# A change to a kernel

A Trainium2 kernel in raw Bass. Each change is traced through the code before it is run; then its result is given, and at the end why.

## The inputs

From the reference program:

~~~python
D_MODEL = 1024
BATCH = 1
SEQ = 512
DEPTH = 1
DEC_BATCH = 1
DEC_SEQ = 1024
PAST_LEN = 128
ATT_HEADS = 4
ATT_QK_DIM = 64
ATT_V_DIM = 2 * ATT_QK_DIM
ATT_WIDTH = ATT_HEADS * ATT_V_DIM
Q_BLOCK = 128
HG_HEADS = 4
HG_K = 128
HG_V = 128
HG_WIDTH = HG_HEADS * HG_V
HG_CHUNK = 64
MIX_WIDTH = ATT_WIDTH + HG_WIDTH
IN_SPLITS = (ATT_HEADS * 2 * ATT_QK_DIM, ATT_HEADS * 2 * ATT_QK_DIM, ATT_WIDTH,
             HG_HEADS * HG_K, HG_HEADS * HG_K, HG_HEADS * HG_K, HG_WIDTH, HG_WIDTH)
IN_WIDTH = sum(IN_SPLITS)
N_EXPERTS = 16
EC_CAPACITY = 2
EXPERT_FF = 1024
EPS = 1e-6
kernel_name = 'hybrid_diffattn_hgrn2_ec_encoder'
_drawn_inputs = setup_inputs
def setup_inputs(seed: int = 0) -> dict:
    key = jax.random.key(seed)
    ks = jax.random.split(key, 20)
    nrm = jax.random.normal
    f32 = jnp.float32
    return {
        'x_prompt': nrm(ks[0], (BATCH, SEQ, D_MODEL), f32),
        'x_sample': nrm(ks[1], (DEC_BATCH, DEC_SEQ, D_MODEL), f32),
        'norm_mix_g': 1.0 + 0.02 * nrm(ks[2], (DEPTH, D_MODEL), f32),
        'w_in': nrm(ks[3], (DEPTH, D_MODEL, IN_WIDTH), f32) * D_MODEL ** -0.5,
        'lambda_q1': 0.1 * nrm(ks[4], (DEPTH, ATT_QK_DIM), f32),
        'lambda_k1': 0.1 * nrm(ks[5], (DEPTH, ATT_QK_DIM), f32),
        'lambda_q2': 0.1 * nrm(ks[6], (DEPTH, ATT_QK_DIM), f32),
        'lambda_k2': 0.1 * nrm(ks[7], (DEPTH, ATT_QK_DIM), f32),
        'diff_subln_g': 1.0 + 0.02 * nrm(ks[8], (DEPTH, ATT_V_DIM), f32),
        'hgrn_lb': 0.5 * nrm(ks[9], (DEPTH, 2, HG_HEADS * HG_K), f32),
        'hgrn_norm_g': 1.0 + 0.02 * nrm(ks[10], (DEPTH, HG_V), f32),
        'w_out': nrm(ks[11], (DEPTH, MIX_WIDTH, D_MODEL), f32) * MIX_WIDTH ** -0.5,
        'norm_ffn_g': 1.0 + 0.02 * nrm(ks[12], (DEPTH, D_MODEL), f32),
        'w_router': nrm(ks[13], (DEPTH, D_MODEL, N_EXPERTS), f32) * D_MODEL ** -0.5,
        'w_gate': nrm(ks[14], (DEPTH, N_EXPERTS, D_MODEL, EXPERT_FF), f32) * D_MODEL ** -0.5,
        'w_up': nrm(ks[15], (DEPTH, N_EXPERTS, D_MODEL, EXPERT_FF), f32) * D_MODEL ** -0.5,
        'w_down': nrm(ks[16], (DEPTH, N_EXPERTS, EXPERT_FF, D_MODEL), f32) * EXPERT_FF ** -0.5,
        'final_norm_g': 1.0 + 0.02 * nrm(ks[17], (D_MODEL,), f32),
    }
def setup_inputs(seed=0):
    import zlib
    import numpy as np
    out = dict(_drawn_inputs(seed))
    spreads = {}
    factors = {'lambda_k1': 3.092,
     'lambda_q2': 3.058,
     'diff_subln_g': 4.29,
     'hgrn_norm_g': 4.728,
     'norm_ffn_g': 4.133,
     'final_norm_g': 2.872}
    for name, (base, spread) in spreads.items():
        noise = np.random.default_rng([zlib.crc32(name.encode()), seed]).standard_normal(out[name].shape)
        drawn = base * np.exp(spread * noise) if base else spread * noise
        out[name] = __import__('jax').numpy.asarray(drawn.astype(out[name].dtype))
    for name, factor in factors.items():
        out[name] = (out[name] * factor).astype(out[name].dtype)
    return out
~~~

## The kernel

This version passes the check below. Parts that the changes do not touch are left out, as marked.

~~~python
from contextlib import ExitStack, contextmanager
import numpy as np
import concourse.bass as bass
from concourse import mybir
F32 = mybir.dt.float32
F32R = mybir.dt.float32r
I32 = mybir.dt.int32
U32 = mybir.dt.uint32
ALU = mybir.AluOpType
ACT = mybir.ActivationFunctionType
AX_X = mybir.AxisListType.X
P = 128
D = 1024
DT = D // P
BLK = 512
BC = BLK // P
HEADS = 4
QK = 64
T_SAMPLE, T_PROMPT = 1024, 512
N_TOK = T_SAMPLE + T_PROMPT
# ... lines 21 to 23 left out
EXPERTS = 16
FF = 1024
FT = FF // P
CAP_SAMPLE, CAP_PROMPT = 2 * T_SAMPLE // EXPERTS, 2 * T_PROMPT // EXPERTS
SLOTS = CAP_PROMPT + CAP_SAMPLE
EPS = 1e-6
LAM_INIT = 0.2
TOP = 8
CHOICES = 3 * CAP_SAMPLE // TOP
CHOICES_BEFORE = {"attention": (10, 16), "out": 28}
PROMPT_ROW = 32
# ... lines 35 to 50 left out
class Signal:
    def __init__(self, sem, per, ahead=True):
        self.sem, self.per = sem, per
        self.start = per if ahead else 0
    def at(self, i, k):
        return i * self.per + (self.start + k + 1)
    def last(self, i):
        return self.at(i, self.per - 1)
# ... lines 59 to 63 left out
        _, signal, k = self.uses[n - 1]
        return signal.sem, signal.at(i if n else i - 1, k)
@contextmanager
def semaphores(nc, prefix):
    made = []
    def sem(name):
        made.append(nc.alloc_semaphore(f"{prefix}_{name}"))
        return made[-1]
# ... lines 72 to 83 left out
        self.sem, self.table, self.shares, self.index = sem, table, shares, index
# ... lines 85 to 99 left out
def build(nc, x_s, x_p, g_mix, w_in, lq1, lk1, lq2, lk2, subln, lb_cols, hg_norm, w_out, g_ffn,
          w_router, w_gate, w_up, w_down, g_final, masks_in, dist_in, ident_in, out_p, out_s):
    h2_dram = nc.dram_tensor("h2_rows", (N_TOK, D), F32, kind="Internal").ap()
    y_dram = nc.dram_tensor("y_rows", (N_TOK, D), F32, kind="Internal").ap()
    with ExitStack() as whole:
        keep = lambda name, shape, dt=F32: whole.enter_context(nc.sbuf_tensor(name, shape, dt))
        psum = whole.enter_context(nc.psum_tensor("psum", [P, 8 * BLK], F32))
        banks = [psum[:, b * BLK:(b + 1) * BLK] for b in range(8)]
        ident = keep("ident", [P, P])
        aff = keep("aff", [48, T_SAMPLE])
        shares, index = keep("shares", [48, P]), keep("index", [48, P], U32)
# ... lines 111 to 146 left out
        sem = c.enter_context(semaphores(nc, "k"))
# ... lines 148 to 202 left out
def mixer_memory(nc, ctx):
    m = Memory()
    sb = lambda name, shape, dt=F32: ctx.enter_context(nc.sbuf_tensor(name, shape, dt))
    T = T_SAMPLE
# ... lines 207 to 216 left out
    m.w_hi = sb("w_hi", [P, 2, HALF, P], F32R)
    m.w_lo = sb("w_lo", [P, 2, HALF, P], F32R)
    m.small = sb("small", [P, 8, 16])
    return m
def stage_memory(nc, ctx, m, stage):
    sb = lambda name, shape: ctx.enter_context(nc.sbuf_tensor(f"{stage}_{name}", shape, F32))
    T = T_SAMPLE
# ... lines 224 to 228 left out
    m.at = sb("at", [P, T // P, P])
# ... lines 230 to 232 left out
def attention_memory(nc, ctx, m, stage):
    sb = lambda name, shape, dt=F32: ctx.enter_context(nc.sbuf_tensor(f"{stage}_{name}", shape, dt))
    T = T_SAMPLE
# ... lines 236 to 243 left out
        sem = c.enter_context(semaphores(nc, f"n{g}"))
# ... lines 245 to 330 left out
        self.hi = Signal(sem("w_hi"), self.units)
        self.lo = Signal(sem("w_lo"), self.units)
# ... lines 333 to 380 left out
        steps = [("unit", u, b, part)]
# ... lines 382 to 426 left out
def hgrn(nc, g, T, w_in, masks_in, consts, banks, mem, chosen):
    NT, NB = T // P, T // BLK
    ident, slope_cols, lb, one_minus_lb, neg_lam, att_g, hg_g, carried, minus_half = consts
    with ExitStack() as c:
        sem = c.enter_context(semaphores(nc, f"h{g}"))
        X, FAR, TURN = banks[0:4], banks[4], banks[5]
        V, Q, FF_, FB, G = range(5)
# ... lines 434 to 509 left out
        with nc.Block() as block:
# ... lines 511 to 522 left out
            def _(pe):
                start_signals(pe, [proj.summed, v_turned, *level_read, k_turned, added, o_summed, o_turned])
                def body(step, i, j):
# ... lines 526 to 536 left out
                    elif kind == "level":
# ... lines 538 to 540 left out
                        for d in range(2):
# ... lines 542 to 567 left out
                            mm.then_inc(level_read[d].sem, 1)
                    elif kind == "k_rows":
# ... lines 570 to 573 left out
                        for n in range(BC):
                            at = b * BLK + n * P
                            mm = pe.transpose(bank[:, n * P:(n + 1) * P], mem.k[d][:, at:at + P], ident[:])
                        mm.then_inc(k_turned.sem, 1)
                    elif kind == "state":
                        d, b = step[1:]
                        bank, uses = X[ds_bank(d, b)], x_uses[ds_bank(d, b)]
# ... lines 581 to 583 left out
                        for n in range(BC):
                            mm = pe.matmul(bank[:, n * P:(n + 1) * P], mem.k_rows[:, b * BC + n, :],
                                           mem.v[:, b * BC + n, :], start=True, stop=True)
                        mm.then_inc(added.sem, 1)
                    elif kind == "o":
# ... lines 589 to 596 left out
                        for n in range(BC):
                            w = b * BC + n
                            parts = [(mem.at[:, w, :], mem.v[:, w, :])]
# ... lines 600 to 603 left out
                            for m, (a, r) in enumerate(parts):
                                mm = pe.matmul(o_bank(b)[:, n * P:(n + 1) * P], a, r, start=(m == 0),
                                               stop=(m == len(parts) - 1))
                        mm.then_inc(o_summed.sem, 1)
                    elif kind == "mix":
# ... lines 609 to 611 left out
                        for n in range(BC):
                            mm = pe.transpose(TURN[:, n * P:(n + 1) * P], mem.normed[:, n, :], ident[:])
                        mm.then_inc(o_turned.sem, 1)
                run_heads(pe, body, *stages)
            @block.scalar
            def _(act):
                start_signals(act, [proj.hi, proj.land_act, q_taken, v_rows, far_placed, k_rows, squared])
                taken = {V: v_turned, Q: q_taken, FF_: gates, FB: gates, G: gate_taken}
                def body(step, i, j):
# ... lines 621 to 630 left out
                    elif kind == "start":
                        act.wait_ge(o_summed.sem, o_summed.last(i - 1))
                        act.wait_ge(proj.land_dve.sem, proj.land_dve.at(i, NB - 1))
                        for d in range(2):
                            act.copy(mem.q[d][:, 0:T], mem.land[Q][:, 0:T]).then_inc(q_taken.sem, 1)
                    elif kind == "v_rows":
# ... lines 637 to 639 left out
                        act.copy(mem.v[:, b * BC:(b + 1) * BC, :], chunked(TURN)).then_inc(v_rows.sem, 1)
                    elif kind == "diag":
# ... lines 642 to 651 left out
                        act.copy(at[64:128, :, 0:64], far[64:128, :, 32:96]).then_inc(far_placed.sem, 1)
                    elif kind == "k_rows":
# ... lines 654 to 656 left out
                        act.copy(mem.k_rows[:, b * BC:(b + 1) * BC, :], chunked(X[kt_bank(d, b)])).then_inc(k_rows.sem, 1)
# ... lines 658 to 668 left out
            def _(dve):
# ... lines 670 to 687 left out
                def body(step, i, j):
# ... lines 689 to 730 left out
                    elif kind == "state":
# ... lines 732 to 735 left out
                        for n in (range(BC) if d == 0 else reversed(range(BC))):
                            w = b * BC + n
                            event, to = (w, w + 1) if d == 0 else (NT - 1 - w, w - 1)
                            if event == NT - 1:
                                continue
                            if event == 0:
                                dve.tensor_copy(mem.state[d][:, to, :], add[:, n * P:(n + 1) * P]).then_inc(state[d].sem, 1)
# ... lines 743 to 770 left out
            def _(pool):
# ... lines 772 to 803 left out
def attention(nc, g, T, w_in, dist_in, consts, banks, mem, chosen):
    NT, NB = T // P, T // BLK
    ident, slope_cols, lb, one_minus_lb, neg_lam, att_g, hg_g, carried, minus_half = consts
    with ExitStack() as c:
        sem = c.enter_context(semaphores(nc, f"a{g}"))
        TURN, OUT = banks[4], banks[5]
        Q, K, V = range(3)
# ... lines 811 to 890 left out
        with nc.Block() as block:
            @block.sync
            def _(sp):
# ... lines 894 to 903 left out
            def _(pe):
                start_signals(pe, [proj.summed, v_turned, scored, w_turned, summed, o_turned])
                def body(step, i, j):
# ... lines 907 to 909 left out
                    elif kind == "v_rows":
# ... lines 911 to 913 left out
                        for n in range(BC):
                            at = b * BLK + n * P
                            mm = pe.transpose(TURN[:, n * P:(n + 1) * P], mem.land[V][:, at:at + P], ident[:])
                        mm.then_inc(v_turned.sem, 1)
                    elif kind == "scores":
# ... lines 919 to 921 left out
                        for b, bank in enumerate(score_banks(t, m)):
                            keys = k_both[m][:, b * BLK:(b + 1) * BLK]
                            pe.matmul(bank[:], q_hi[m][:, t * P:(t + 1) * P], keys, start=True, stop=False)
                            mm = pe.matmul(bank[:], q_lo[m][:, t * P:(t + 1) * P], keys, start=False, stop=True)
                        mm.then_inc(scored.sem, 1)
                    elif kind == "turn":
# ... lines 928 to 930 left out
                        for n in range(BC):
                            at = b * BLK + n * P
                            mm = pe.transpose(TURN[:, n * P:(n + 1) * P], weights[t % 2][:, at:at + P], ident[:])
                        mm.then_inc(w_turned.sem, 1)
                    elif kind == "out":
# ... lines 936 to 940 left out
                        for n in range(NT):
                            mm = pe.matmul(OUT[:, (t % BC) * P:(t % BC + 1) * P], w_keys[:, n, :], mem.v[:, n, :],
                                           start=(n == 0), stop=(n == NT - 1))
                        mm.then_inc(summed.sem, 1)
                    elif kind == "mix":
# ... lines 946 to 948 left out
                        for n in range(BC):
                            mm = pe.transpose(TURN[:, n * P:(n + 1) * P], mem.normed[:, n, :], ident[:])
                        mm.then_inc(o_turned.sem, 1)
                run_heads(pe, body, *stages)
            @block.scalar
            def _(act):
                start_signals(act, [proj.hi, proj.land_act, k_first, q_first, v_rows, exped, w_rows, squared])
                def body(step, i, j):
# ... lines 957 to 959 left out
                    elif kind == "land":
# ... lines 961 to 965 left out
                        for b in range(NB):
                            act.wait_ge(proj.summed.sem, proj.summed.at(j, (2 * n + 1) * NB + b))
                            to, of = mem.land[n][:, b * BLK:(b + 1) * BLK], proj.banks[proj.bank_of(n, b)]
                            act.copy(to, of).then_inc(proj.land_act.sem, 1)
                    elif kind == "v_rows":
# ... lines 971 to 973 left out
                        act.copy(mem.v[:, b * BC:(b + 1) * BC, :], chunked(TURN)).then_inc(v_rows.sem, 1)
                    elif kind == "take":
                        act.wait_ge(proj.land_act.sem, proj.land_act.at(j, NB * K + NB - 1))
                        act.wait_ge(scored.sem, scored.last(j - 1))
                        for m in range(2):
                            act.copy(k_both[m][rows_of(m), 0:T], mem.land[K][rows_of(m), 0:T]).then_inc(k_first.sem, 1)
                        for m in range(2):
                            for half in range(2):
                                high = act.activation(q_hi[m][rows_of(half), 0:T], mem.land[Q][rows_of(m), 0:T], ACT.Copy,
                                                      scale=slope_cols[rows_of(m), 0, bass.ds(j, 1)])
                            high.then_inc(q_first.sem, 1)
# ... lines 985 to 991 left out
                    elif kind == "turn":
# ... lines 993 to 995 left out
                        act.copy(w_keys[:, b * BC:(b + 1) * BC, :], chunked(TURN)).then_inc(w_rows.sem, 1)
# ... lines 997 to 1006 left out
            def _(dve):
                carry = Carrier(dve, carried[0], minus_half)
                start_signals(dve, [proj.lo, slopes, taken, biased, ratio, weighed, scales, rescaled, normed, mixed])
                def body(step, i, j):
# ... lines 1011 to 1015 left out
                    elif kind == "take":
                        dve.wait_ge(dist_ready, 16)
                        dve.wait_ge(scored.sem, scored.last(j - 1))
                        for m in range(2):
                            dve.wait_ge(k_first.sem, k_first.at(j, m))
                            made = dve.tensor_tensor(k_both[m][rows_of(1 - m), 0:T], mem.land[K][rows_of(m), 0:T],
                                                    k_both[m][rows_of(m), 0:T].bitcast(F32), ALU.subtract)
                        made.then_inc(taken.sem, 1)
                        for m in range(2):
                            dve.wait_ge(q_first.sem, q_first.at(j, m))
                            for half in range(2):
                                made = dve.scalar_tensor_tensor(q_lo[m][rows_of(half), 0:T], mem.land[Q][rows_of(m), 0:T],
                                                               slope_cols[rows_of(m), 0, bass.ds(j, 1)],
                                                               q_hi[m][rows_of(m), 0:T].bitcast(F32), ALU.mult, ALU.subtract)
                        made.then_inc(taken.sem, 1)
                        dve.tensor_copy(slope_now, slope_cols[:, 1, bass.ds(j, 1)]).then_inc(slopes.sem, 1)
# ... lines 1032 to 1080 left out
                    elif kind == "mix":
                        b = step[1]
                        dve.wait_ge(o_turned.sem, o_turned.at(i, b))
                        out = mem.mixT[:, bass.ds(i, 1), b * BLK:(b + 1) * BLK]
# ... lines 1085 to 1087 left out
            def _(pool):
# ... lines 1089 to 1097 left out
def project_out(nc, g, T, x, row, w_out, g_ffn, w_router, consts, banks, mem, aff, h2_dram, y_dram,
                chosen):
    NT = T // P
    ident, minus_half = consts[0], consts[-1]
    with ExitStack() as c:
        sem = c.enter_context(semaphores(nc, f"o{g}"))
# ... lines 1104 to 1106 left out
        w_hi, w_lo = sem("w_hi"), sem("w_lo")
# ... lines 1108 to 1116 left out
        router = mem.masks[:].rearrange("p a b -> p (a b)")[:, 0:DT * EXPERTS].rearrange("p (n e) -> p n e", e=EXPERTS)
# ... lines 1118 to 1120 left out
        rows = aff[0:16, :] if row == 0 else aff[PROMPT_ROW:PROMPT_ROW + 16, :]
        chunked = lambda bank: bank[:].rearrange("p (n c) -> p n c", c=P)
        with nc.Block() as block:
            @block.sync
            def _(sp):
                for k in range(DT):
# ... lines 1127 to 1129 left out
                    if k >= 4:
                        sp.wait_ge(w_lo, k - 3)
                    sp.dma_start(raw[k % 4][:], w_out[0, k * P:(k + 1) * P, :]).then_inc(w_in[k % 4], 16)
                for t in range(NT + 1):
# ... lines 1134 to 1137 left out
                    if t:
# ... lines 1139 to 1142 left out
                        sp.dma_start(h2_dram[at:at + P, :], h2[(t - 1) % 2][:]).then_inc(h_out[(t - 1) % 2], 16)
# ... lines 1144 to 1147 left out
            def _(pe):
                def transposes(t):
                    pe.wait_ge(normed, t + 1)
                    for b in range(2):
                        if t:
                            pe.wait_ge(h_turned, 2 * (t - 1) + b + 1)
                        for n in range(4):
                            at = (4 * b + n) * P
                            mm = pe.transpose(banks[4 + b][:, n * P:(n + 1) * P], h2[t % 2][:, at:at + P], ident[:])
                        mm.then_inc(turned, 1)
                def route(t):
# ... lines 1159 to 1163 left out
                    for n in range(DT):
                        mm = pe.matmul(banks[6][:, 0:EXPERTS], h2T[:, n, :], router[:, n, :], start=(n == 0),
                                       stop=(n == DT - 1))
                    mm.then_inc(logits, 1)
                def turn_shares(t):
# ... lines 1169 to 1171 left out
                    pe.transpose(banks[7][0:EXPERTS, 0:P], a_row, ident[:]).then_inc(shares_turned, 1)
                for t in range(NT + 1):
                    if t < NT:
                        if t >= 2:
                            pe.wait_ge(added, 2 * (t - 1))
                        for half in range(2):
                            u = 2 * t + half
                            pe.wait_ge(m_lo, u + 1)
                            for n in range(HALF):
                                k = half * HALF + n
                                if t == 0:
                                    pe.wait_ge(w_lo, k + 1)
                                for h in range(2):
                                    out = banks[2 * (t % 2) + h][:]
                                    hi, lo = (w[:, k, h * BLK:(h + 1) * BLK] for w in (mem.hT_hi, mem.hT_lo))
                                    pe.matmul(out, mem.w_hi[:, u % 2, n, :], hi, start=(k == 0), stop=False)
                                    pe.matmul(out, mem.w_hi[:, u % 2, n, :], lo, start=False, stop=False)
                                    mm = pe.matmul(out, mem.w_lo[:, u % 2, n, :], hi, start=False, stop=(k == DT - 1))
                            mm.then_inc(m_used, 1)
# ... lines 1191 to 1201 left out
            def _(act):
                def split(u):
# ... lines 1204 to 1206 left out
                    act.copy(mem.w_hi[:, u % 2, :, :], mem.mixT[:, half * HALF:(half + 1) * HALF, t * P:(t + 1) * P]).then_inc(m_hi, 1)
# ... lines 1208 to 1212 left out
                def take_turned(t):
                    for b in range(2):
# ... lines 1215 to 1217 left out
                        act.copy(h2T[:, 4 * b:4 * b + 4, :], chunked(banks[4 + b])).then_inc(h_turned, 1)
# ... lines 1219 to 1224 left out
                def place(t):
                    act.wait_ge(shares_turned, t + 1)
                    act.copy(rows[:, t * P:(t + 1) * P], banks[7][0:EXPERTS, 0:P]).then_inc(placed, 1)
                split(0)
                split(1)
                for k in range(DT):
                    act.wait_ge(w_in[k % 4], 16 * (k // 4 + 1))
                    act.copy(mem.hT_hi[:, k, :], raw[k % 4][:]).then_inc(w_hi, 1)
# ... lines 1233 to 1247 left out
            def _(pool):
# ... lines 1249 to 1252 left out
            def _(dve):
                def split(u):
                    dve.wait_ge(m_hi, u + 1)
                    t, half = divmod(u, 2)
                    dve.tensor_tensor(mem.w_lo[:, u % 2, :, :], mem.mixT[:, half * HALF:(half + 1) * HALF, t * P:(t + 1) * P],
                                      mem.w_hi[:, u % 2, :, :].bitcast(F32), ALU.subtract).then_inc(m_lo, 1)
                def rows_of(t):
# ... lines 1260 to 1264 left out
                    for h in range(2):
                        part = slice(h * BLK, (h + 1) * BLK)
                        dve.tensor_tensor(x1[t % 2][:, part], banks[2 * (t % 2) + h][:], xr[t % 2][:, part],
                                          ALU.add).then_inc(added, 1)
                def norm(t):
                    dve.wait_ge(squared, t + 1)
                    dve.tensor_scalar(ms[:, t:t + 1], ss[:, t:t + 1], 1.0 / D, EPS, ALU.mult, ALU.add).then_inc(mean, 1)
# ... lines 1272 to 1290 left out
                for k in range(DT):
                    dve.wait_ge(w_hi, k + 1)
                    dve.tensor_tensor(mem.hT_lo[:, k, :], raw[k % 4][:], mem.hT_hi[:, k, :].bitcast(F32),
                                      ALU.subtract).then_inc(w_lo, 1)
# ... lines 1295 to 1309 left out
def choose(nc, ctx, ident, banks, aff, shares, index):
    index_cols = ctx.enter_context(nc.sbuf_tensor("index_cols", [P, 2, EXPERTS], I32))
    gate_cols = ctx.enter_context(nc.sbuf_tensor("gate_cols", [P, 2, EXPERTS], F32))
    with ExitStack() as c:
        sem = c.enter_context(semaphores(nc, "c"))
        sb = lambda name, shape, dt=F32: c.enter_context(nc.sbuf_tensor(name, shape, dt))
        index_f = sb("index_f", [48, P])
        filled, found, turned, taken = sem("filled"), sem("found"), sem("turned"), sem("taken")
        prompt = slice(PROMPT_ROW, PROMPT_ROW + EXPERTS)
        rounds = Rounds(found, aff[prompt, 0:T_PROMPT], shares[prompt, :], index[prompt, :])
        steps = 3 * CAP_PROMPT // TOP
        with nc.Block() as block:
            @block.gpsimd
            def _(pool):
                pool.memset(index_f[:], 0.0).then_inc(filled, 1)
            @block.vector
            def _(dve):
                dve.wait_ge(filled, 1)
                for n in range(steps):
                    rounds.step(dve, n)
                dve.wait_ge(found, steps)
# ... lines 1331 to 1336 stand in the diff
                dve.tensor_copy(index_cols[:, 1, :], banks[0][:, 0:EXPERTS]).then_inc(taken, 1)
                dve.tensor_copy(gate_cols[:, 0, :], banks[1][:, PROMPT_ROW:PROMPT_ROW + EXPERTS]).then_inc(taken, 1)
# ... lines 1339 to 1345 stand in the diff
def experts(nc, ctx, w_gate, w_up, w_down, ident, minus_half, psum, banks, index_cols, gate_cols, h2_dram, y_dram):
    RAW, PARTS, PAIRS, UNITS = 8, 4, EXPERTS // 2, 3 * DT
    Q = DT // 2
    with ExitStack() as c:
        sem = c.enter_context(semaphores(nc, "e"))
# ... lines 1351 to 1359 stand in the diff
                  slice(CAP_PROMPT, SLOTS): hid_parts[:, :, CAP_PROMPT + SLOTS:]}
        sample_slots = slice(CAP_PROMPT, SLOTS)
        silu, hid = sb("silu", [P, FT, SLOTS]), sb("hid", [P, FT, SLOTS])
        low_rows = sb("low_rows", [CAP_PROMPT, D])
        result_p, result_s = sb("result_p", [CAP_PROMPT, D]), sb("result_s", [P, D])
        carried_act = sb("carried_act", [P, 1])
# ... lines 1366 to 1371 stand in the diff
        turned = Signal(sem("turned"), 2 * 4)
        x_hi_made, x_lo_made = Signal(sem("x_hi_made"), 2 * 4), Signal(sem("x_lo_made"), 2 * 4)
        gate_first, up_first = Signal(sem("gate_first"), 2 * 4), Signal(sem("up_first"), 2 * 4)
        gate_sum, silued = Signal(sem("gate_sum"), 2 * 4), Signal(sem("silued"), 2 * 4)
# ... lines 1376 to 1383 stand in the diff
            first = (p + {"gate": 0, "up": 1, "down": 0, "turn": 1}[stage]) % 2
            return banks[4 * first:4 * first + 4]
        def pair_of_banks(p, stage, b):
            first = 4 * ((p + {"gate": 0, "up": 1}[stage]) % 2) + 2 * b
            both = psum[:, first * BLK:(first + 2) * BLK].rearrange("p (n c) -> p n c", c=BLK)
            return [both[:, :, part * SLOTS:(part + 1) * SLOTS] for part in range(2)]
        def next_of(i, p):
            return (i, 1) if p == 0 else (i + 1, 0)
        def pair_steps(i, last):
            out = []
            after = {Q - 1: ("gate", 0), Q: ("silu", 0), 2 * Q - 1: ("up", 0), 2 * Q: ("high", 0), 2 * Q + 1: ("low", 0),
                     3 * Q - 1: ("gate", 1), 3 * Q: ("silu", 1), 4 * Q - 1: ("up", 1), 4 * Q: ("high", 1), 4 * Q + 1: ("low", 1)}
            for p in range(2):
                for n in range(UNITS):
                    ahead = n + PARTS - 1
                    if ahead < UNITS:
                        out.append(("split", i, p, ahead))
                    elif not (last and p == 1):
                        out.append(("split", *next_of(i, p), ahead - UNITS))
# ... lines 1403 to 1409 left out
        def run(eng, body):
            body("gather", 0, 0)
            body("turn", 0, 0)
            body("gather", 0, 1)
            for n in range(PARTS - 1):
                body("split", 0, 0, n)
            with eng.Fori(0, PAIRS - 1) as i:
                for step in pair_steps(i, False):
# ... lines 1418 to 1424 stand in the diff
                start_signals(sp, raw_in)
                def loads(i):
                    for p in range(2):
                        e = sp.snap(2 * i + p)
                        for n in range(UNITS):
                            sp.wait_ge(lo.sem, lo.at(i, p * UNITS + n - RAW))
                            s = n % RAW
                            if n < 4 * Q:
                                w, h = (w_gate, w_up)[n // Q % 2], n // (2 * Q)
                                at = (n % Q) * 2 * P
                                src = w[0, bass.ds(e, 1), at:at + 2 * P, h * BLK:(h + 1) * BLK].rearrange("e (a p) f -> p (e a) f", p=P)
                                to = raw[:, s, :].rearrange("p (a f) -> p a f", f=BLK)
                            else:
                                at = (n - 4 * Q) * P
                                src, to = w_down[0, bass.ds(e, 1), at:at + P, :].rearrange("e p f -> p e f"), raw[:, s:s + 1, :]
                            sp.dma_start(to, src).then_inc(raw_in[s].sem, 16)
                with sp.Fori(0, PAIRS) as i:
                    loads(i)
            @block.tensor
            def _(pe):
# ... lines 1445 to 1458 stand in the diff
                        pe.wait_ge(lo.sem, lo.at(i, p * UNITS + n))
                        if n < 4 * Q:
                            stage, h = ("gate", "up")[n // Q % 2], n // (2 * Q)
                            if n == 0:
                                pe.wait_ge(x_lo_made.sem, x_lo_made.at(i, 4 * p + 3))
# ... lines 1464 to 1467 left out
                                pe.wait_ge(gate_sum.sem, gate_sum.at(i, 4 * p + 1))
                            elif n == 3 * Q:
                                pe.wait_ge(up_sum.sem, up_sum.at(i, 4 * p + 1))
                            for a in range(2):
                                k = 2 * (n % Q) + a
# ... lines 1473 to 1481 stand in the diff
                            if k % 2 == 0:
                                pe.wait_ge(hid_lo_made.sem, hid_lo_made.at(i, 4 * p + k // 2))
                            if k == 0:
                                pe.wait_ge(gate_sum.sem, gate_sum.at(i, 4 * p + 3))
                            out = half(p, "down")
                            a, b = hid_hi[sample_slots][:, k, :], hid_lo[:, k, sample_slots]
                            both = hid_both[:, k, :]
                            for h in range(2):
                                u, v = (w[:, s, h * BLK:(h + 1) * BLK] for w in (w_hi, w_lo))
# ... lines 1491 to 1495 left out
                                mm = pe.matmul(out[h][:], both, v, start=False, stop=last)
                        mm.then_inc(used.sem, 1)
                run(pe, body)
            @block.scalar
            def _(act):
                start_signals(act, [hi, x_hi_made, gate_first, up_first, silued, hid_hi_made, scaled_low, scaled_s])
                def body(kind, i, p, n=None):
                    if kind == "split":
                        s = n % RAW
                        act.wait_ge(raw_in[s].sem, raw_in[s].at(i, 16 * (p * (UNITS // RAW) + n // RAW) + 15))
                        act.wait_ge(used.sem, used.at(i, p * UNITS + n - PARTS))
                        act.copy(w_hi[:, n % PARTS, :], raw[:, s, :]).then_inc(hi.sem, 1)
                    elif kind == "turn":
# ... lines 1509 to 1515 stand in the diff
                            e = 4 * p + 2 * n + b
                            act.wait_ge(product.sem, product.at(i, e - 4))
                            act.copy(silu[:, 2 * (e % 4):2 * (e % 4) + 2, :], pair_of_banks(p, "gate", b)[0]).then_inc(gate_first.sem, 1)
                    elif kind == "up":
                        act.wait_ge(used.sem, used.at(i, p * UNITS + (2 * n + 2) * Q - 1))
                        for b in range(2):
                            e = 4 * p + 2 * n + b
                            act.wait_ge(hid_lo_made.sem, hid_lo_made.at(i, e - 4))
                            act.copy(hid[:, 2 * (e % 4):2 * (e % 4) + 2, :], pair_of_banks(p, "up", b)[0]).then_inc(up_first.sem, 1)
# ... lines 1525 to 1529 left out
                    elif kind == "high":
                        act.wait_ge(used.sem, used.at(i, p * UNITS - 1))
                        for e in (4 * p + 2 * n, 4 * p + 2 * n + 1):
                            part = (slice(None), slice(2 * (e % 4), 2 * (e % 4) + 2), slice(None))
                            act.wait_ge(product.sem, product.at(i, e))
                            for slots, to in hid_hi.items():
                                made = act.copy(to[part], hid[part][:, :, slots])
                            made.then_inc(hid_hi_made.sem, 1)
                    elif kind == "result":
                        act.wait_ge(used.sem, used.at(i, p * UNITS + UNITS - 1))
                        act.wait_ge(written.sem, written.at(i, p - 1))
                        act.copy(carried_act[:], minus_half[:, 0:1])
                        for h in range(2):
                            act.activation(low_rows[:, h * BLK:(h + 1) * BLK], half(p, "down")[h][CAP_PROMPT:P, :], ACT.Copy,
                                           scale=gate_cols[CAP_PROMPT:P, 0, bass.ds(2 * i + p, 1)]).then_inc(scaled_low.sem, 1)
                        for h in range(2):
                            act.activation(result_s[:, h * BLK:(h + 1) * BLK], half(p, "down")[2 + h][:], ACT.Copy,
                                           scale=gate_cols[:, 1, bass.ds(2 * i + p, 1)]).then_inc(scaled_s.sem, 1)
                run(act, body)
            @block.vector
            def _(dve):
                start_signals(dve, [lo, x_lo_made, gate_sum, up_sum, product, hid_lo_made, scaled_p])
                def body(kind, i, p, n=None):
                    if kind == "split":
                        dve.wait_ge(hi.sem, hi.at(i, p * UNITS + n))
                        dve.tensor_tensor(w_lo[:, n % PARTS, :], raw[:, n % RAW, :], w_hi[:, n % PARTS, :].bitcast(F32),
                                          ALU.subtract).then_inc(lo.sem, 1)
# ... lines 1557 to 1564 stand in the diff
                            part = silu[:, 2 * (e % 4):2 * (e % 4) + 2, :]
                            second = pair_of_banks(p, "gate", b)[1]
                            dve.wait_ge(gate_first.sem, gate_first.at(i, e))
                            dve.tensor_tensor(part, part, second, ALU.add).then_inc(gate_sum.sem, 1)
                    elif kind == "up":
                        for b in range(2):
                            e = 4 * p + 2 * n + b
                            part = hid[:, 2 * (e % 4):2 * (e % 4) + 2, :]
                            second = pair_of_banks(p, "up", b)[1]
                            dve.wait_ge(up_first.sem, up_first.at(i, e))
                            dve.tensor_tensor(part, part, second, ALU.add).then_inc(up_sum.sem, 1)
                        for b in range(2):
                            e = 4 * p + 2 * n + b
                            part = (slice(None), slice(2 * (e % 4), 2 * (e % 4) + 2), slice(None))
# ... lines 1579 to 1581 left out
                    elif kind == "low":
                        for e in (4 * p + 2 * n, 4 * p + 2 * n + 1):
                            part = (slice(None), slice(2 * (e % 4), 2 * (e % 4) + 2), slice(None))
                            dve.wait_ge(hid_hi_made.sem, hid_hi_made.at(i, e))
                            for slots, high in hid_hi.items():
                                made = dve.tensor_tensor(hid_lo[part][:, :, slots], hid[part][:, :, slots], high[part].bitcast(F32), ALU.subtract)
                            made.then_inc(hid_lo_made.sem, 1)
                    elif kind == "result":
                        for h in range(2):
                            dve.wait_ge(scaled_low.sem, scaled_low.at(i, 2 * p + h))
                            dve.scalar_tensor_tensor(result_p[:, h * BLK:(h + 1) * BLK], half(p, "down")[h][0:CAP_PROMPT, :],
                                                     gate_cols[0:CAP_PROMPT, 0, bass.ds(2 * i + p, 1)],
# ... lines 1594 to 1596 left out
            def _(pool):
                start_signals(pool, [indexed, written])
                carry = Carrier(pool, carried_pool, minus_half)
                def body(kind, i, p, n=None):
                    if kind == "gather":
                        pool.wait_ge(turned.sem, turned.at(i, 4 * p - 1))
                        carry()
# ... lines 1604 to 1614 stand in the diff
                        carry()
                        for rows, index in ((result_p, index_p), (result_s, index_s)):
                            pool.indirect_dma_start(y_dram, bass.IndirectOffsetOnAxis(ap=index[:, p:p + 1], axis=0), rows[:], None,
                                                    compute_op=ALU.add).then_inc(scattered.sem, 16)
                        pool.wait_ge(scattered.sem, scattered.at(i, 32 * p + 31))
# ... lines 1620 to 1630 left out
def finish(nc, g_final, minus_half, y_dram, out_p, out_s):
    NT = N_TOK // P
    SLOTS_Y = 4
    with ExitStack() as c:
        sem = c.enter_context(semaphores(nc, "f"))
        sb = lambda name, shape: c.enter_context(nc.sbuf_tensor(name, shape, F32))
        y, out, junk, g_row = sb("y", [P, SLOTS_Y, D]), sb("out", [P, SLOTS_Y, D]), sb("junk", [P, D]), sb("g_row", [P, D])
# ... lines 1638 to 1640 left out
        with nc.Block() as block:
            @block.sync
            def _(sp):
# ... lines 1644 to 1649 left out
            def _(act):
                def store(t):
                    to = out_s[t * P:(t + 1) * P, :] if t < T_SAMPLE // P else out_p[t * P - T_SAMPLE:(t + 1) * P - T_SAMPLE, :]
                    act.wait_ge(normed, t + 1)
                    act.dma_start(to, out[:, t % SLOTS_Y, :]).then_inc(y_out[t % SLOTS_Y], 16)
# ... lines 1655 to 1666 left out
            def _(pool):
# ... lines 1668 to 1671 left out
            def _(dve):
                dve.wait_ge(g_in, 16)
                for t in range(NT):
                    dve.wait_ge(squared, t + 1)
                    dve.tensor_scalar(ms[:, t:t + 1], ss[:, t:t + 1], 1.0 / D, EPS, ALU.mult, ALU.add).then_inc(mean, 1)
# ... lines 1677 to 1681 left out
def kernel(**inputs):
# ... lines 1683 to 1685 left out
    arrays = {
        "x_s": a["x_sample"].reshape(T_SAMPLE, D), "x_p": a["x_prompt"].reshape(T_PROMPT, D),
# ... lines 1688 to 1692 left out
        "w_router": np.ascontiguousarray(a["w_router"].reshape(DT, P, EXPERTS).transpose(1, 0, 2)),
# ... lines 1694 to 1699 left out
    out_p = nc.dram_tensor("out_prompt", (T_PROMPT, D), F32, kind="ExternalOutput").ap()
    out_s = nc.dram_tensor("out_sample", (T_SAMPLE, D), F32, kind="ExternalOutput").ap()
    build(nc, **args, out_p=out_p, out_s=out_s)
    r = run_bass_kernel_spmd(nc, [{f"in_{n}": v for n, v in arrays.items()}], core_ids=[0]).results[0]
    return r["out_prompt"].reshape(1, T_PROMPT, D), r["out_sample"].reshape(1, T_SAMPLE, D)
~~~

## The check

Each version is built for the chip and then run in the instruction-level simulator with its race detector on. The run must end, and the outputs must be finite and agree with the reference within bounds. A version can fail by a data race, a semaphore race, a deadlock, NaN or inf, wrong values, a read of memory that it has not written, or a refusal by the build. The simulator fills memory that was never written with NaN and refuses most reads of bytes that still belong to an earlier tile. The race detector takes semaphore waits and drains, with what follows from them, as order. Queue order serves between TensorE's matmuls and transposes, except in the row-tile case below; on another engine it does not order a compute instruction's write after an earlier compute instruction's read, whatever the distance. It also counts as data races, when nothing orders them, two engines on one PSUM bank and 32-partition quadrant, reads included; two matmuls from different row tiles of one tiling mode into one bank and quadrant; and two Pool instructions in which different Q7 cores both read or both write the same 16 partitions, the cores being counted from each operand's start partition. A wait on an engine's compute instruction covers its earlier compute instructions. Most reads of SBUF or PSUM bytes last written under another tensor's name are refused, padding included.

## Change 1, to the kernel above

~~~diff
--- before.py
+++ after.py
@@ -1331,6 +1331,7 @@
                 for part in ((slice(0, EXPERTS), slice(None)), (prompt, slice(0, CAP_PROMPT))):
                     dve.tensor_copy(index_f[part], index[part]).then_inc(found, 1)
                 dve.tensor_copy(shares[prompt, CAP_PROMPT:P], shares[prompt, 0:CAP_PROMPT]).then_inc(found, 1)
+                dve.tensor_copy(index_f[prompt, CAP_PROMPT:P], index[prompt, 0:CAP_PROMPT]).then_inc(found, 1)
                 dve.wait_ge(turned, 1)
                 dve.tensor_scalar(index_cols[:, 0, :], banks[0][:, PROMPT_ROW:PROMPT_ROW + EXPERTS],
                                   float(T_SAMPLE), None, ALU.add).then_inc(taken, 1)
@@ -1339,7 +1340,7 @@
                 dve.tensor_copy(gate_cols[:, 1, :], banks[1][:, 0:EXPERTS]).then_inc(taken, 1)
             @block.tensor
             def _(pe):
-                pe.wait_ge(found, steps + 3)
+                pe.wait_ge(found, steps + 4)
                 pe.transpose(banks[0][:, 0:48], index_f[:], ident[0:48, 0:48])
                 pe.transpose(banks[1][:, 0:48], shares[:], ident[0:48, 0:48]).then_inc(turned, 1)
     return index_cols, gate_cols
@@ -1351,9 +1352,9 @@
         sb = lambda name, shape, dt=F32: c.enter_context(nc.sbuf_tensor(name, shape, dt))
         raw = sb("raw", [P, RAW, FF])
         w_hi, w_lo = sb("we_hi", [P, PARTS, FF], F32R), sb("we_lo", [P, PARTS, FF], F32R)
-        rows_p, rows_s = sb("rows_p", [CAP_PROMPT, D]), sb("rows_s", [P, D])
-        x_parts = sb("x_parts", [P, DT, 2, SLOTS], F32R)
-        x_hi, x_lo = (x_parts[:, :, n, :] for n in range(2))
+        rows_p, rows_s = sb("rows_p", [P, D]), sb("rows_s", [P, D])
+        x_parts = [sb(f"x_parts{p}", [P, DT, 2, SLOTS], F32R) for p in range(2)]
+        x_hi, x_lo = ([x[:, :, n, :] for x in x_parts] for n in range(2))
         hid_parts = sb("hid_parts", [P, FT, 2 * SLOTS], F32R)
         hid_both, hid_lo = hid_parts[:, :, 0:2 * CAP_PROMPT], hid_parts[:, :, CAP_PROMPT:CAP_PROMPT + SLOTS]
         hid_hi = {slice(0, CAP_PROMPT): hid_parts[:, :, 0:CAP_PROMPT],
@@ -1366,6 +1367,7 @@
         carried_pool = sb("carried_pool", [P, 6])
         index_p = sb("index_p", [CAP_PROMPT, 2], I32)
         index_s = sb("index_s", [P, 2], I32)
+        index_both = sb("index_both", [P, 1], I32)
         raw_in = [Signal(sem(f"raw_in{s}"), 2 * 16 * UNITS // RAW) for s in range(RAW)]
         hi, lo = Signal(sem("hi"), 2 * UNITS), Signal(sem("lo"), 2 * UNITS)
         used = Signal(sem("used"), 2 * UNITS)
@@ -1376,8 +1378,8 @@
         up_sum, product = Signal(sem("up_sum"), 2 * 4), Signal(sem("product"), 2 * 4)
         hid_hi_made, hid_lo_made = Signal(sem("hid_hi_made"), 2 * 4), Signal(sem("hid_lo_made"), 2 * 4)
         scaled_low, scaled_p, scaled_s = (Signal(sem(s), 2 * 2) for s in ("scaled_low", "scaled_p", "scaled_s"))
-        indexed = Signal(sem("indexed"), 2 * 2)
-        gathered = Signal(sem("gathered"), 2 * 32, ahead=False)
+        indexed = Signal(sem("indexed"), 4 + 2)
+        gathered = Signal(sem("gathered"), 32 + 16, ahead=False)
         scattered = Signal(sem("scattered"), 2 * 32, ahead=False)
         written = Signal(sem("written"), 2)
         def half(p, stage):
@@ -1418,7 +1420,12 @@
                     body(*step)
             for step in pair_steps(PAIRS - 1, True):
                 body(*step)
-        pair_of_tiles = lambda bank: bank[:, 0:2 * SLOTS].rearrange("p (n c) -> p n c", c=SLOTS)
+        TILE = 2 * CAP_PROMPT + CAP_SAMPLE
+        two_tiles = lambda bank: bank[:].rearrange("p (n c) -> p n c", c=TILE)
+        def turned_parts(p, parts, tiles):
+            if p == 0:
+                return [(parts[0][:, tiles, :], slice(CAP_PROMPT, TILE)), (parts[1][:, tiles, 0:CAP_PROMPT], slice(0, CAP_PROMPT))]
+            return [(parts[1][:, tiles, CAP_PROMPT:SLOTS], slice(2 * CAP_PROMPT, TILE))]
         with nc.Block() as block:
             @block.sync
             def _(sp):
@@ -1445,14 +1452,14 @@
                 start_signals(pe, [used, turned])
                 def body(kind, i, p, n=None):
                     if kind == "turn":
-                        pe.wait_ge(gathered.sem, gathered.at(i, 32 * p + 31))
+                        pe.wait_ge(gathered.sem, gathered.at(i, 16 * p + 31))
                         pe.wait_ge(product.sem, product.at(i, 4 * p - 1))
                         for b, bank in enumerate(half((p - 1) % 2, "turn")):
                             for k in range(2):
                                 at = (2 * b + k) * P
-                                pe.transpose(bank[:, k * SLOTS + CAP_PROMPT:(k + 1) * SLOTS], rows_s[:, at:at + P], ident[:])
-                                mm = pe.transpose(bank[:, k * SLOTS:k * SLOTS + CAP_PROMPT], rows_p[:, at:at + P],
-                                                  ident[0:CAP_PROMPT, 0:CAP_PROMPT])
+                                if p == 0:
+                                    pe.transpose(bank[:, k * TILE:k * TILE + 2 * CAP_PROMPT], rows_p[:, at:at + P], ident[:])
+                                mm = pe.transpose(bank[:, k * TILE + 2 * CAP_PROMPT:(k + 1) * TILE], rows_s[:, at:at + P], ident[:])
                             mm.then_inc(turned.sem, 1)
                     elif kind == "unit":
                         s = n % PARTS
@@ -1473,9 +1480,9 @@
                                 for m in range(HALF):
                                     at = slice(a * BLK + m * P, a * BLK + (m + 1) * P)
                                     out = half(p, stage)[m]
-                                    pe.matmul(out[:, 0:2 * SLOTS], w_hi[:, s, at], x_parts[:, k, :, :], start=(k == 0),
+                                    pe.matmul(out[:, 0:2 * SLOTS], w_hi[:, s, at], x_parts[p][:, k, :, :], start=(k == 0),
                                               stop=False, skip_group_check=True)
-                                    mm = pe.matmul(out[:, SLOTS:2 * SLOTS], w_lo[:, s, at], x_hi[:, k, :], start=False,
+                                    mm = pe.matmul(out[:, SLOTS:2 * SLOTS], w_lo[:, s, at], x_hi[p][:, k, :], start=False,
                                                    stop=(k == DT - 1), skip_group_check=True)
                         else:
                             k = n - 4 * Q
@@ -1509,7 +1516,9 @@
                         act.wait_ge(used.sem, used.at(i, p * UNITS - FT - 1))
                         for b, bank in enumerate(half((p - 1) % 2, "turn")):
                             act.wait_ge(turned.sem, turned.at(i, 4 * p + b))
-                            act.copy(x_hi[:, 2 * b:2 * b + 2, :], pair_of_tiles(bank)).then_inc(x_hi_made.sem, 1)
+                            for to, columns in turned_parts(p, x_hi, slice(2 * b, 2 * b + 2)):
+                                made = act.copy(to, two_tiles(bank)[:, :, columns])
+                            made.then_inc(x_hi_made.sem, 1)
                     elif kind == "gate":
                         act.wait_ge(used.sem, used.at(i, p * UNITS + (2 * n + 1) * Q - 1))
                         for b in range(2):
@@ -1557,8 +1566,10 @@
                     elif kind == "turn":
                         for b, bank in enumerate(half((p - 1) % 2, "turn")):
                             dve.wait_ge(x_hi_made.sem, x_hi_made.at(i, 4 * p + b))
-                            dve.tensor_tensor(x_lo[:, 2 * b:2 * b + 2, :], pair_of_tiles(bank),
-                                              x_hi[:, 2 * b:2 * b + 2, :].bitcast(F32), ALU.subtract).then_inc(x_lo_made.sem, 1)
+                            tiles = slice(2 * b, 2 * b + 2)
+                            for (to, columns), (high, _) in zip(turned_parts(p, x_lo, tiles), turned_parts(p, x_hi, tiles)):
+                                made = dve.tensor_tensor(to, two_tiles(bank)[:, :, columns], high.bitcast(F32), ALU.subtract)
+                            made.then_inc(x_lo_made.sem, 1)
                     elif kind == "gate":
                         for b in range(2):
                             e = 4 * p + 2 * n + b
@@ -1604,11 +1615,18 @@
                         e = bass.ds(2 * i + p, 1)
                         pool.tensor_copy(index_p[:, p:p + 1], index_cols[0:CAP_PROMPT, 0, e]).then_inc(indexed.sem, 1)
                         pool.tensor_copy(index_s[:, p:p + 1], index_cols[:, 1, e]).then_inc(indexed.sem, 1)
-                        pool.wait_ge(indexed.sem, indexed.at(i, 2 * p + 1))
+                        if p == 0:
+                            for n, (half_of, second) in enumerate(((slice(0, CAP_PROMPT), 1), (slice(CAP_PROMPT, P), 0))):
+                                if n:
+                                    pool.wait_ge(indexed.sem, indexed.at(i, 2))
+                                pool.tensor_copy(index_both[half_of, :], index_cols[half_of, 0, bass.ds(2 * i + second, 1)]
+                                                 ).then_inc(indexed.sem, 1)
+                        pool.wait_ge(indexed.sem, indexed.at(i, 2 * p + 3))
                         carry()
-                        for rows, index in ((rows_p, index_p), (rows_s, index_s)):
-                            pool.indirect_dma_start(rows[:], None, h2_dram, bass.IndirectOffsetOnAxis(ap=index[:, p:p + 1], axis=0)
-                                                    ).then_inc(gathered.sem, 16)
+                        for rows, index in ((rows_p, index_both[:]), (rows_s, index_s[:, p:p + 1])):
+                            if p == 0 or rows is rows_s:
+                                pool.indirect_dma_start(rows[:], None, h2_dram, bass.IndirectOffsetOnAxis(ap=index, axis=0)
+                                                        ).then_inc(gathered.sem, 16)
                     elif kind == "result":
                         pool.wait_ge(scaled_p.sem, scaled_p.at(i, 2 * p + 1))
                         pool.wait_ge(scaled_s.sem, scaled_s.at(i, 2 * p + 1))
~~~

### Trace

1. The diff, hunk by hunk.
- `choose`, DVE: adds a copy of `index[prompt, 0:64]` into `index_f[prompt, 64:128]`, incrementing `found`.
- `choose`, PE: the wait becomes `steps + 4`.
- `experts`, memory: `rows_p` becomes [128, 1024]; `x_parts` becomes two tensors, with `x_hi` and `x_lo` lists of views; `index_both` [128, 1] I32 is new.
- Signals: `indexed` has 6 per trip, `gathered` 48.
- `TILE` = 256, `two_tiles` and `turned_parts` replace `pair_of_tiles`.
- PE: the `gathered` wait, the transposes into half-bank tiles, and matmuls from `x_parts[p]` and `x_hi[p]`.
- ACT and DVE: one or two operations per bank for `x_hi` and `x_lo`.
- Pool: two index copies at p = 0, new `indexed` waits, and the `rows_p` gather only at p = 0.

2. `choose`. CAP_PROMPT = 64, so `steps` = 24. The DVE increments `found` by 24 from the rounds, 2 from the `part` loop, 1 from shares and 1 from the new copy: 28. PE waits for 28. Is the new source ready? `dve.wait_ge(found, steps)` stands before the existing copies, and the prompt copy reads the same 64 columns. The destination was cleared by Pool under `filled`, which the DVE awaited; the loop writes only columns 0:64 of these rows. Nothing unordered overlaps it.

3. What reaches `index_cols`? Transposing `index_f` gives prompt indices on partitions 0-63 and again on 64-127 of `banks[0][:, 32:48]`. Adding 1024 yields prompt rows of `h2_dram` from 1024 up to at most 1535, inside N_TOK = 1536. All 128 partitions of `index_cols[:, 0, :]` are written.

4. Which expert lands where? The first new copy has `second` = 1: `index_both[0:64]` receives expert 2i+1. The second has `second` = 0: partitions 64-127 receive expert 2i. After transposition, tile columns 0:64 belong to p = 1, 64:128 to p = 0, and 128:256 to the sample rows. At p = 0, `slice(CAP_PROMPT, TILE)` is 64:256, 192 columns into `parts[0]`; columns 0:64 go into `parts[1][..., 0:64]`. At p = 1, columns 128:256 go into `parts[1][..., 64:192]`. The shapes [128,2,192], [128,2,64] and [128,2,128] agree on both sides. Each expert gets its own rows.

5. `indexed` starts at 6, and at(i,k) = 6i + 6 + k + 1. For i = 0 and p = 0, the copies take it to 7, 8, then 9 with the first half. The wait at(0,2) is 9; the second half makes 10; the wait at(0,3) is 10. At p = 1 it reaches 12 and at(0,5) is 12. Trip 3 waits for 27, 28 and 30, and the last trip, i = 7, for 51, 52 and 54. All match.

6. Can Q7 cores clash? The second-half copy starts at partition 64, so core 0 handles 64-79, which core 4 handled in the `index_s` copy, on both read and write sides. The wait at(i,2) stands between them and covers the earlier carry too. The next Pool operation, `carry()`, comes after at(i,3). The Trainium skill's GPSIMD page warns that successive Pool instructions do not synchronise the cores; here both neighbours are separated by semaphore waits.

7. `gathered`: two 16-increments at p = 0 and one at p = 1, 48 in all. PE waits at(i,31) = 48i+32, then at(i,47) = 48i+48. Could DMAs from p = 1 fill the first count? `pool.wait_ge(turned.sem, turned.at(i, 3))` holds them until turn (i,0) has ended, after PE met 48i+32. Gather (i+1,0) waits for turn (i,1). The shared semaphore therefore has no mixture, and each full count means landed data, as the skill's DMA page requires.

8. Reuse of `rows_p`, `rows_s` and `index_both`. Gather (i+1,0) waits for the last `turned` of (i,1), so the `rows_p` reads of (i,0) and its gather's index reads are complete. Gather (i,1) overwrites only `rows_s`, after turn (i,0). The p = 0 gather fills all 128 rows before PE reads them. `index_p` remains the source for the 64-row scatter, so doubling the gather does not double any addition.

9. PSUM. Two tiles of 256 fp32 are exactly 512, one bank. At p = 0 each bank gets four transposes at 0:128, 128:256, 256:384 and 384:512. At p = 1 only 128:256 and 384:512 are written, and `turned_parts` reads only those. Turn p = 0 uses banks 0-3. The previous p = 1 down stage uses 4-7, and its up stage used 0-3. `product.at(i, -1)` follows the reads of those up banks. ACT copies each bank after its `turned`, DVE after the last ACT copy of that bank, and the next gate starts after the fourth `x_lo_made`. No bank is read by both at once.

10. The riskiest write: turn (i+1,0) now stores prompt columns into `x_parts[1]` while pair i's p = 1 is still running. Is PE still reading it? ACT waits `used.at(i+1, -9)`, the same value as `used.at(i, 39)`: unit 24 + 15, the last gate/up unit of p = 1. Units 16-23 are down units and read `hid_*` instead. The `x_lo` writes follow `x_hi_made`, so that wait covers them as well. At i = 0 the initial 48 increments satisfy the value 40.

11. Turn (i,1) fills only columns 64:192 of `x_parts[1]`; do columns 0:64 survive? Their next writer is turn (i+1,0), after all p = 1 gate/up units. Before n = 0 at p = 1, `x_lo_made.at(i, 7)` covers both turns' DVE writes and, through `x_hi_made`, ACT's. A middle trip behaves the same; in the last, no (8,0) turn exists. Every column is written under its own name before its first read.

12. Operands. The DVE subtraction has one PSUM and one SBUF input, within the one-PSUM-input rule of the skill's PSUM page. Outputs are SBUF F32R as before. Pool touches only SBUF. `x_parts` grows by 12,288 B per partition; `rows_p` already reserved its width on every partition. The named `experts` buffers come to about 132 KiB against roughly 208 KiB; the full total cannot be formed because some allocation lines are left out.

13. Weighing. Counts, mapping, bank use and core separation all close. The riskiest new access is the early write into `x_parts[1]`, closed by `act.wait_ge(used.sem, used.at(i, p * UNITS - FT - 1))`. The forecast is a pass, the residue being the unseen allocations and gather placement.

Verdict before the run: it passes the check (chance of passing: 91 in 100).

### Result

The version passed the check. It also gave the right result on a Trainium2 chip.

## Why change 1 passed

A near version failed with a data race:

~~~text
RaceCondition: Serialization hazard (Pool instruction with Q7 core 4 reading SBUF partitions 64-79 then Pool instruction with Q7 core 0 reading SBUF partitions 64-79): the earlier instruction is Pool instruction #215 and engine Pool is only synchronized with Pool instructions through #212 when the current instruction issues; two Q7 cores both reading, or both writing, the same 16 SBUF partitions at the same time can corrupt data and hang the Pool engine (seen on trn2 hardware). Make the Pool engine wait for the earlier instruction's completion before it issues the current one.
Earlier instruction:
[cut]
~~~

From that version to this one:

~~~diff
--- before.py
+++ after.py
@@ -1617,5 +1617,7 @@
                         pool.tensor_copy(index_s[:, p:p + 1], index_cols[:, 1, e]).then_inc(indexed.sem, 1)
                         if p == 0:
-                            for half_of, second in ((slice(0, CAP_PROMPT), 1), (slice(CAP_PROMPT, P), 0)):
+                            for n, (half_of, second) in enumerate(((slice(0, CAP_PROMPT), 1), (slice(CAP_PROMPT, P), 0))):
+                                if n:
+                                    pool.wait_ge(indexed.sem, indexed.at(i, 2))
                                 pool.tensor_copy(index_both[half_of, :], index_cols[half_of, 0, bass.ds(2 * i + second, 1)]
                                                  ).then_inc(indexed.sem, 1)
~~~

The riskiest spot is the second copy into `index_both`. In a Pool compute instruction the cores are counted from each operand's start partition (a settled rule). `pool.tensor_copy(index_s[:, p:p + 1], index_cols[:, 1, e])` starts at 0, so core 4 handles partitions 64-79. The copy of `slice(CAP_PROMPT, P)` starts at 64, so core 0 handles 64-79, reading `index_cols` and writing `index_both`.

`pool.wait_ge(indexed.sem, indexed.at(i, 2))` separates them. At i = 0 the copies bring `indexed` to 7, 8 and 9, and the wait asks for 9. The first-half copy gives the 9, and by the check a wait on a compute instruction covers the engine's earlier compute ones. The wait `indexed.at(i, 3)`, 10, then precedes `carry()`.

The near version lacks only that wait between the halves. Its message names core 4 then core 0 reading partitions 64-79, with Pool synchronised only through #212 while the earlier instruction is #215. Instruction #215 is likely the `index_s` copy and the current one the second-half copy; the message prints no buffer names. That both reads touch different columns does not matter: the message counts cores and partitions. The first-half copy starts at 0 and keeps the same core map, so it needs no such wait.

The trace in hindsight. Step 6 decided it: it named core 0 against core 4 on 64-79 and the wait `at(i,2)`, which is just the line the near version lacks. The recounts hold: 28 for `found`; 9, 10 and 12 for `indexed` at i = 0; 51, 52 and 54 at i = 7; 48 per trip for `gathered`; 40 for the first `used` wait; 12,288 B of growth. Step 6 took the earlier `carry()` from left-out `Carrier` lines, and step 10 took the initial 48 increments from the left-out `start_signals`. Step 12 left the space total open because of unseen allocations; the build settles it. The chip result shows that this version ran correctly; the near version on a chip is not run.

To carry over. When a change adds a Pool copy that starts at a partition other than 0 beside copies that start at 0, count the cores from each operand's start partition. Then look for a completion wait between any two copies in which different cores read, or write, the same 16 partitions.
